# A change to a kernel

A Trainium2 kernel in raw Bass. Each change is traced through the code before it is run; then its result is given, and at the end why.

## The inputs

From the reference program:

~~~python
D_MODEL = 1024
BATCH = 1
SEQ = 512
DEPTH = 2
CTX_LEN = 256
GRID_W = 64
D_MIX = D_MODEL
ML_HEADS = 4
ML_DV = D_MIX // (2 * ML_HEADS)
ML_DK = ML_DV // 2
ML_CHUNK = 64
CONV_W = 5
NA_HEADS = 8
NA_DH = (D_MIX - ML_HEADS * ML_DV) // NA_HEADS
NA_WIN_H = 8
NA_WIN_W = 16
NA_QB = 16
NA_BAND_W = 2 * NA_WIN_W
ROPE_BASE = 10000.0
PEER_HEADS = 8
PEER_NKEYS = 128
PEER_EXPERTS = PEER_NKEYS * PEER_NKEYS
PEER_TOPK = 16
PEER_DKEY = 256
PEER_TB = 128
N_MOD = 6
ML_QK_W = 2 * ML_HEADS * ML_DK
ML_V_W = ML_HEADS * ML_DV
ML_G_W = 4 * ML_HEADS
NA_W = NA_HEADS * NA_DH
D_IN = ML_QK_W + 2 * ML_V_W + ML_G_W + 3 * NA_W
DEEPNORM_ALPHA = (2.0 * DEPTH) ** 0.25
DEEPNORM_BETA = (8.0 * DEPTH) ** -0.25
LN_EPS = 1e-5
kernel_name = 'hybrid_mlstm_natten_peer_dit'
_drawn_inputs = setup_inputs
def setup_inputs(seed: int = 0) -> dict:
    key = jax.random.key(seed)
    ks = jax.random.split(key, 20)
    f32 = jnp.float32
    def nrm(k, shape, scale):
        return scale * jax.random.normal(k, shape, f32)
    L = DEPTH
    gate_base = jnp.repeat(jnp.array([0.0, 3.0, 0.0, 3.0], f32), ML_HEADS)
    return {
        'x': nrm(ks[0], (BATCH, SEQ, D_MODEL), 1.0),
        'c': nrm(ks[1], (BATCH, D_MODEL), 1.0),
        'ctx': nrm(ks[2], (BATCH, CTX_LEN, D_MODEL), 1.0),
        'c_ctx': nrm(ks[3], (D_MODEL,), 1.0),
        'ada_w': nrm(ks[4], (L, D_MODEL, N_MOD * D_MODEL), D_MODEL ** -0.5),
        'ada_b': nrm(ks[5], (L, N_MOD * D_MODEL), 0.02),
        'w_in': nrm(ks[6], (L, D_MODEL, D_IN), D_MODEL ** -0.5),
        'b_gate': gate_base + nrm(ks[7], (L, ML_G_W), 0.1),
        'conv_w': nrm(ks[8], (L, CONV_W, ML_QK_W), CONV_W ** -0.5),
        'ml_norm_w': 1.0 + nrm(ks[9], (L, ML_V_W), 0.1),
        'na_rpb': nrm(ks[10], (L, NA_HEADS, 2 * NA_WIN_H - 1, 2 * NA_WIN_W - 1), 0.1),
        'w_out': nrm(ks[11], (L, D_MIX, D_MODEL), DEEPNORM_BETA * D_MIX ** -0.5),
        'ln1_w': 1.0 + nrm(ks[12], (L, D_MODEL), 0.1),
        'ln1_b': nrm(ks[13], (L, D_MODEL), 0.02),
        'peer_wq': nrm(ks[14], (L, D_MODEL, PEER_HEADS * PEER_DKEY), D_MODEL ** -0.5),
        'peer_keys': nrm(ks[15], (L, PEER_HEADS, 2, PEER_NKEYS, PEER_DKEY // 2), (PEER_DKEY // 2) ** -0.5),
        'peer_up': nrm(ks[16], (L, PEER_EXPERTS, D_MODEL), D_MODEL ** -0.5),
        'peer_down': nrm(ks[17], (L, PEER_EXPERTS, D_MODEL), DEEPNORM_BETA),
        'ln2_w': 1.0 + nrm(ks[18], (L, D_MODEL), 0.1),
        'ln2_b': nrm(ks[19], (L, D_MODEL), 0.02),
    }
def setup_inputs(seed=0):
    import zlib
    import numpy as np
    out = dict(_drawn_inputs(seed))
    spreads = {}
    factors = {'na_rpb': 4.967}
    for name, (base, spread) in spreads.items():
        noise = np.random.default_rng([zlib.crc32(name.encode()), seed]).standard_normal(out[name].shape)
        drawn = base * np.exp(spread * noise) if base else spread * noise
        out[name] = jnp.asarray(drawn.astype(out[name].dtype))
    for name, factor in factors.items():
        out[name] = (out[name] * factor).astype(out[name].dtype)
    return out
~~~

## The kernel

This version passes the check below. Parts that the changes do not touch are left out, as marked.

~~~python
import itertools
from contextlib import ExitStack
import numpy as np
import concourse.bass as bass
from concourse import mybir
F32 = mybir.dt.float32
U32 = mybir.dt.uint32
BF16 = mybir.dt.bfloat16
ALU = mybir.AluOpType
ACT = mybir.ActivationFunctionType
AX = mybir.AxisListType
P = 128
D = 1024
KD = D // P
L = 2
CTX, SEQ = 256, 512
NT, NCT = (CTX + SEQ) // P, CTX // P
T = CTX + SEQ
GRID_W = 64
ROWS = SEQ // GRID_W
MLH, DV, DK = 4, 128, 64
NAH, DH = 8, 64
QB, BAND, WIN = 16, 32, 16
NBAND = GRID_W // QB
BAND_LO = [min(max(b * QB - WIN // 2, 0), GRID_W - BAND) for b in range(NBAND)]
LOC = ROWS * BAND
N_MOD = 6
SH1, SC1, G1, SH2, SC2, G2 = range(N_MOD)
D_IN = 3088
COL_ML, COL_V, COL_O, COL_G, COL_NQ, COL_NK, COL_NV = 0, 512, 1024, 1536, 1552, 2064, 2576
PH, NKEY, TOPK = 8, 128, 16
# ... lines 32 to 40 left out
LEAD = 2
# ... lines 42 to 49 left out
    at, closed, n = {}, {}, ADA_FIRST_JOB
# ... lines 51 to 58 left out
C_ID, C_ROT, C_TRI, C_IOTA, C_KEEP, C_MASK, C_COS, C_SIN, C_END = 0, 128, 256, 512, 528, 528, 1552, 2064, 2576
# ... lines 60 to 83 left out
class Chain:
    def __init__(self, eng, sem, token=None):
        self.eng, self.sem, self.token, self.n = eng, sem, token, 0
# ... lines 87 to 89 left out
        self.eng.wait_ge(self.sem, self.n)
        return ins
    def restart(self):
# ... lines 93 to 104 stand in the diff
        for k in range(KD):
            jobs += [("T", k, "x", "v"), ("T", k, "c", "a")]
        jobs += [("G", 0, "x", "a"), ("G", 0, "c", "a")]
        def ml(c):
            return [("M", c, "x", "a"), ("M", c, "c", "a")]
        jobs += ml(0) + ml(1) + [("X", 0, "x", "v")] + ml(2) + [("R", 0, "x", "v")] + ml(3) + [("R", 1, "x", "v")]
        for kind in "QK":
            for c in range(4):
                jobs += [(kind, c, "x", "va"[c % 2]), (kind, c, "c", "av"[c % 2])]
                if kind == "Q" and c < 2:
                    jobs.append(("R", 2 + c, "x", "v"))
        for t in range(NT):
# ... lines 117 to 123 stand in the diff
    return sum(j[0] == "B" for j in jobs)
def chunk_order(l):
    return [("M", 2), ("M", 3)] + [("K", c) for c in range(4)] if l else [(kind, c) for kind in "MQK" for c in range(4)]
# ... lines 127 to 129 left out
SECTIONS = (COL_NQ, COL_NK, COL_O, COL_NV, COL_V, COL_ML)
BANDS_SECTION = SECTIONS.index(COL_NV)
SLICES = 4
PIECES = 4
CTX_AT = NT - NCT
SCORE_PLAN = {(CTX_AT - 1, 5): ((0,), 5, 13), (CTX_AT - 1, 6): ((1, 2), 0, 16), (CTX_AT - 1, 7): ((3, 4), 0, 16),
              (CTX_AT, 0): ((5, 6, 7), 0, 14), (CTX_AT, 1): ((8, 9, 10), 2, 16), (CTX_AT, 2): ((11, 12, 13), 0, 16),
              (CTX_AT, 3): ((14, 15), 0, 8)}
SCORE_SLOTS = 5
LAST_TURN_AT = 14
TURN_X = (CTX_AT, 3, 8)
# ... lines 141 to 146 stand in the diff
    if (t, h) not in SCORE_PLAN:
        return []
    heads, a, b = SCORE_PLAN[t, h]
# ... lines 150 to 160 left out
    at, kept = {}, {}
# ... lines 162 to 191 left out
SETTLE_AT = ((10, 12, 14), (10, 12), (10, 11, 13))
MODULATE_AT = (11, 14)
MODULATE_EARLY = (1, 3)
SQRT_AT = 14
# ... lines 196 to 205 left out
OUT_BANK = (6, 7)
# ... lines 207 to 209 left out
def turn_items(l):
    pairs, tiles, items = len(attention_pairs(l)), NT - (0 if l < L - 1 else NCT), []
# ... lines 212 to 220 left out
def first_job(jobs, kind):
    return min(n for n, j in enumerate(jobs) if j[0] == kind)
# ... lines 223 to 236 left out
def build(nc, xin, cT, consts, ada_w, ada_b, w_in, wg, bg, convw, ml_norm_w, bias, w_out, ln1, wqT, keysT,
          updown, ln2, mod_d, negm_d, out):
    with ExitStack() as ctx:
        def sb(name, shape, dt=F32):
            return ctx.enter_context(nc.sbuf_tensor(name, shape, dt))
        X = sb("X", [P, NT, D])
        CN = sb("CN", [P, C_KEEP])
# ... lines 244 to 251 left out
        ident = CN[:, C_ID:C_ID + P]
        rot = CN[:, C_ROT:C_ROT + P]
        iota = CN[:, C_IOTA:C_IOTA + TOPK]
        class Region:
            def __init__(self, at=0):
                self.at = at
            def __call__(self, *shape):
                n = int(np.prod(shape))
                v = arena[:, self.at:self.at + n]
                self.at += n
                assert self.at <= ARENA_W, self.at
                if len(shape) == 2:
                    return v.rearrange("p (a b) -> p a b", a=shape[0])
                if len(shape) == 3:
                    return v.rearrange("p (a b c) -> p a b c", a=shape[0], b=shape[1])
                if len(shape) == 4:
                    return v.rearrange("p (a b c d) -> p a b c d", a=shape[0], b=shape[1], c=shape[2])
                return v
# ... lines 270 to 273 left out
        def mod_scalar(l, v, i, cnd):
            return modcol[:, l, 2 * v + i // 4, i % 4, cnd:cnd + 1]
# ... lines 276 to 281 left out
        vband = r(2 * NBAND + NCT, 512)
        vml_at = r.at
        vml = r(NT, MLH, DV + 1)
# ... lines 285 to 321 left out
        uTc = r(KD, CTX)
        raw4 = r(4, 776)
        line_at = [lines_end, r.at, nq_at + 4 * SEQ, vband_at + KD * SEQ, sigo_at]
        assert r.at + T <= mixer_top + KD * T and lines_end + T <= wtok_at + 2 * KD * 512
        r = Region(wtok_at + KD * 512 + KEEP_LOW)
        wv1_at = r.at
        wv1 = r(KD, 512)
        line_at.append(r.at)
        r = Region(r.at + T)
        cvs1 = r(2, 776)
# ... lines 332 to 338 stand in the diff
            return sum(chunk_slot(l, m) == chunk_slot(l, n) for m in range(n))
        def chunk_user(l, n):
            users = [m for m in range(n) if chunk_slot(l, m) == chunk_slot(l, n)]
# ... lines 342 to 377 left out
        for at in (vband_at + MLH * T, line_at[5]):
# ... lines 379 to 473 left out
        psum = ctx.enter_context(nc.psum_tensor("psum", [P, 8, 512], F32))
        ps = [psum[:, i, :] for i in range(8)]
        sems = {}
        def sem(name):
            if name not in sems:
                sems[name] = ctx.enter_context(nc.semaphore(name))
            return sems[name]
# ... lines 481 to 497 left out
        ahead_at, ahead_kept_at = ahead_plan()
# ... lines 499 to 505 left out
        def _(e):
# ... lines 507 to 512 left out
            e.dma_start(X[:], xin.rearrange("(t p) d -> p t d", p=P)).then_inc(sem("x_loaded"), 16)
# ... lines 514 to 516 left out
            for l in range(L):
# ... lines 518 to 521 left out
                if l:
                    e.wait_ge(sem("experts.key_mm"), NT * PH)
                    for j in range(len(SECTIONS) * KD):
                        if j >= SLICES:
                            e.wait_ge(sem("ahead.slice_mm"), j - SLICES + 1)
                        col = SECTIONS[j // KD]
                        e.dma_start(wslice[:, j % SLICES], wv[:, j % KD, col:col + 512]).then_inc(sem(f"ahead.slice_loaded{j % SLICES}"), 16)
                    e.wait_ge(sem("experts.slot_done"), NT * PH * TOPK)
# ... lines 530 to 538 left out
                if l:
                    e.wait_ge(sem("experts.tile_done"), NT)
# ... lines 541 to 553 left out
                def load_negm(d):
                    for o in range(2):
                        e.dma_start(negm[l][d][:, 2 * o:2 * o + 2, :], negm_d[l, d:d + 1, o:MLH:2, :].to_broadcast([P, 2, T])).then_inc(sem(f"mixer.negm_loaded{d}"), 16)
                def load_pairs(d):
                    parts = [(0, NCT * P, T)] if l else ([(0, P, T)] if d == 0 else [(0, 0, P), (1, NCT * P, T)])
                    for s, a, b in parts:
                        for o in range(2):
                            e.dma_start(qe_of[l][d][o * DK:(o + 1) * DK, :, s * P:s * P + b - a],
                                        negm_d[l, d:d + 1, o:MLH:2, a:b].to_broadcast([DK, 2, b - a])).then_inc(sem(f"mixer.pairs_loaded{d}"), 16)
# ... lines 563 to 565 left out
                for n, (kind, c) in enumerate(order):
# ... lines 567 to 575 left out
                    if l and n == 2:
                        e.dma_start(wv1, wv[:, :, COL_V:COL_V + 512]).then_inc(sem("mixer.wtok_loaded0"), 16)
                    if l and n == 3:
                        e.dma_start(wb1, wv[:, :, COL_NV:COL_NV + 512]).then_inc(sem("mixer.wtok_loaded1"), 16)
# ... lines 580 to 583 left out
                if l:
                    store_negm()
                    e.wait_ge(sem("mixer.negm_stored"), 32)
                    e.wait_ge(sem("mixer.proj_mm"), last_job(jobs, "V"))
# ... lines 588 to 591 left out
                if l == 0:
                    e.wait_ge(sem("mixer.negm_stored"), 32)
                    e.wait_ge(sem("mixer.proj_mm"), last_job(jobs, "X"))
# ... lines 595 to 598 left out
                    e.wait_ge(sem("mixer.proj_mm"), last_job(jobs, "V"))
# ... lines 600 to 618 left out
                e.wait_ge(sem("mixer.num_ready"), MLH * (NT - t0))
# ... lines 620 to 654 left out
            for t in range(NT - NCT):
                e.wait_ge(sem("experts.tile_done"), t + 1)
                e.dma_start(out[0, t * P:(t + 1) * P, :], X[:, NCT + t, :]).then_inc(sem("out_stored"), 16)
            e.wait_ge(sem("out_stored"), 16 * (NT - NCT))
        @block.tensor
        def _(e):
# ... lines 661 to 686 left out
            for l in range(L):
                q_ctx = l < L - 1
# ... lines 689 to 721 left out
                def mixing_inputs_ready():
                    for w in "va":
                        e.wait_ge(sem(f"mixer.proj_evac_{w}"), sum(j[3] == w for j in jobs[:first_job(jobs, "B")]))
                    e.wait_ge(sem("mixer.rope_done"), 4)
                    e.wait_ge(sem("mixer.silu_ctx"), 4 if q_ctx else 2)
                def keys_and_scores(x):
                    if l and x == 0:
                        turn_k(TURN_TILES[0])
                        turn_k(TURN_TILES[1])
                    turn_k(TURN_TILES[x + t0])
                    tile_scores(t0 + x)
                def state(x):
# ... lines 734 to 741 left out
                    for d in range(2):
                        for o in range(2):
                            mm = e.matmul(ps[4 + x % 4][o * DK:(o + 1) * DK, d * (DV + 1):(d + 1) * (DV + 1)], kw_of[l][:, d, n, 2 * c + o, :],
                                          vml[:, scan_tile(d, n), 2 * c + o, :], start=True, stop=True)
                    mm.then_inc(sem("mixer.state_mm"), 1)
                n_t = {w: sum(j[3] == w for j in jobs[:first_job(jobs, "G")]) for w in "va"}
                chunk_no = -1
                for n, (kind, i, part, ev) in enumerate(jobs):
                    count[ev] += 1
# ... lines 751 to 756 stand in the diff
                        e.wait_ge(sem("ahead.kept"), PIECES * (len(SECTIONS) - 1) + n - 1)
                    if bank_user(jobs, l, n) is not None:
                        w, val = freed[bank_user(jobs, l, n)]
                        e.wait_ge(sem(f"mixer.proj_evac_{w}"), val)
                    bank = ps[job_bank(jobs, l, n)]
# ... lines 762 to 771 stand in the diff
                            e.wait_ge(sem("mixer.small_loaded"), 144)
                        piece = width // GATE_STRIPS
                        for k in range(KD):
# ... lines 775 to 778 left out
                    elif kind in "MQK":
                        c = chunk_order(l).index((kind, i))
                        e.wait_ge(sem(f"mixer.wch_loaded{chunk_slot(l, c)}"), 16 * (2 if chunk_slot(l, c) == 3 else chunk_rank(l, c) + 1))
                        for k in range(KD):
                            mm = e.matmul(bank[:, 0:width], wch_of(l, c, k), u_cols(l, k, cols.start, cols.stop), start=(k == 0), stop=(k == KD - 1))
                    elif kind == "R":
                        e.wait_ge(sem("mixer.silu_done"), i + 1)
                        mm = e.matmul(bank[:], rot, ysil_of(l, i), start=True, stop=True)
                    elif kind == "X":
                        e.wait_ge(sem("mixer.gates_done"), 1)
                        for a, g in enumerate(gate_lines[l][0:4]):
                            for t in range(NT):
                                o = (a * NT + t) * 8
# ... lines 792 to 823 stand in the diff
                            ada_slice(group, k)
                        if ADA_CLOSED.get(n - 1) == ADA_PER_LAYER:
                            e.wait_ge(sem("mod_row"), ADA_PER_LAYER + 1)
# ... lines 827 to 873 left out
                e.wait_ge(sem("mixer.h_done"), MLH * (NT - t0) - 2)
                keep_clock(ps[4], 3)
                def turn(n):
                    e.wait_ge(sem("mixer.p_ready"), n + 1)
                    if n == 0:
                        e.wait_ge(sem("mixer.bands_placed"), 16 * BAND_DMAS)
                        e.wait_ge(sem("mixer.h_done"), MLH * (NT - t0) - 2)
                    if n == 2:
                        e.wait_ge(sem("mixer.h_done"), MLH * (NT - t0))
                    bank = bank_for(("job", n))
                    for a in range(0 if pairs[n // 2][0] < NBAND else 2, 4):
                        mm = e.transpose(bank[:, a * P:(a + 1) * P], prob[:, n % JOB_SLOTS, a * P:(a + 1) * P], ident)
                    mm.then_inc(sem("mixer.pT_mm"), 1)
                def values(p):
# ... lines 888 to 890 left out
                        e.wait_ge(sem("mixer.o_att"), p - 1)
                    first = 0 if b < NBAND else 2
# ... lines 893 to 899 stand in the diff
                    e.wait_ge(sem("mixer.mlout"), k + 1)
                    bank = bank_for(("tile", k))
                    for h in range(MLH):
                        mm = e.transpose(bank[:, h * P:(h + 1) * P], H[:, t0 + k, h * P:(h + 1) * P], ident)
# ... lines 904 to 965 left out
                def weigh(t, n, k, first=False, last=False):
# ... lines 967 to 970 left out
                    mm.then_inc(sem("experts.slot_done"), 1)
# ... lines 972 to 980 left out
                def unit(t, h, key_head, turn=None):
                    un = t * PH + h
                    for k in range(TOPK):
                        if k == TURN_AT and turn is not None:
                            turn_u(turn)
                        if key_head is not None and KEY_AT <= k < KEY_AT + KD:
                            if k == KEY_AT:
                                e.wait_ge(sem("experts.route_read"), un + LEAD + 2)
                                e.sem_inc(sem("pe_token"), 1)
                            key_score(key_head, ps[2], k - KEY_AT)
                        weigh(t, un * TOPK, k, h == 0 and k == 0 if isinstance(h, int) else False, h == PH - 1 and k == TOPK - 1 if isinstance(h, int) else False)
                def ahead_score(n, k):
                    if k == 0:
                        if n == 0:
                            e.wait_ge(sem("experts.route_read"), CTX_AT * PH + 1)
                        if n >= 2:
                            e.wait_ge(sem("ahead.score_kept"), n - 1)
                        if n == PH:
                            e.wait_ge(sem("experts.uT_ready"), CTX_AT + 2)
                    key_score(n % PH, ps[2 + n % 2], k)
                def turn_x(k):
                    if k == 0:
                        e.wait_ge(sem("experts.tile_done"), CTX_AT)
                    if k >= 2:
                        e.wait_ge(sem("ahead.u_kept"), k - 1)
# ... lines 1006 to 1011 stand in the diff
                        e.wait_ge(sem(f"ahead.slice_loaded{j % SLICES}"), 16 * (j // SLICES + 1))
                    if x == 0 and k == 0:
                        if a < 2:
                            e.wait_ge(sem("ahead.score_kept"), 2 * PH - 1 + a)
                        else:
                            e.wait_ge(sem("ahead.u_kept"), KD - 3 + a)
                    if x == 0 and a == 0:
                        e.wait_ge(sem("ahead.u_kept"), k + 1)
# ... lines 1020 to 1025 stand in the diff
                        mm = e.matmul(bank, w[:, a * P:(a + 1) * P], uTx[:, k, :], start=(k == 0), stop=(k == KD - 1), skip_group_check=True)
                    if a == PIECES - 1:
                        mm.then_inc(sem("ahead.slice_mm"), 1)
                def weigh_quarters(t, n, k, first, last):
                    e.wait_ge(sem("experts.diag_ready"), n + (k + 1))
                    for hf in range(2):
                        for i in range(2):
                            rows, o = slice(64 * i, 64 * i + 64), 64 * (i ^ hf)
                            mm = e.matmul(ps[ACCUMULATORS[t % 2][hf]][o:o + 64, :], diag[rows, k % DIAGS, rows],
                                          ring[k % RING][rows, D + hf * 512:D + (hf + 1) * 512], start=first, stop=last, skip_group_check=True)
                    mm.then_inc(sem("experts.slot_done"), 1)
                def ahead_unit(t, h):
                    un = t * PH + h
                    for k in range(TOPK):
                        if (t, h, k) == (CTX_AT, 0, LAST_TURN_AT):
                            turn_u(CTX_AT + 1)
                        for n, kk in scores_in_slot(t, h, k):
# ... lines 1043 to 1048 stand in the diff
                def folding_unit(h, turn=None):
                    for k in range(TOPK):
                        if k == TURN_AT and turn is not None:
                            turn_u(turn)
                        if k in FOLD_AT:
                            fold(h + LEAD + 1, FOLD_AT.index(k))
# ... lines 1055 to 1089 left out
        def _(e):
# ... lines 1091 to 1095 left out
            for l in range(L):
                q_ctx = l < L - 1
# ... lines 1098 to 1101 left out
                def silu(c):
# ... lines 1103 to 1107 left out
                    if q_ctx or c >= 2:
                        e.activation(mlqk[:, c, 0:CTX], cvs_of(l, c)[:, 0:CTX], ACT.Silu).then_inc(sem("mixer.silu_ctx"), 1)
# ... lines 1110 to 1130 left out
                def gates_exp():
# ... lines 1132 to 1134 left out
                    e.activation(eB, eB, ACT.Exp, scale=-1.0).then_inc(sem("mixer.gates_done"), 1)
                done = 0
                for n, (kind, i, part, ev) in enumerate(jobs):
                    if kind == "B" and l == 0:
                        b = n - first_job(jobs, "B")
                        if b < 3:
                            decays(1, b)
                        elif b < 5:
                            pair_exps(b - 3)
                    if ev != "a":
                        continue
# ... lines 1146 to 1151 stand in the diff
                        e.wait_ge(sem("mixer.rope_done"), 4)
                    e.wait_ge(sem("mixer.proj_mm"), n + 1)
                    if kind == "T":
                        cnd = 1 if part == "x" else 0
                        ins = e.activation(u_cols(l, i, tc.start, tc.stop), bank[:, 0:width], ACT.Identity, scale=mod_scalar(l, SC1, i, cnd),
                                           bias=mod_scalar(l, SH1, i, cnd))
                    elif kind == "G":
                        if i == 0 and part == "x":
# ... lines 1160 to 1186 left out
                    if kind == "G" and part == "c":
# ... lines 1188 to 1190 left out
                        e.activation(lnl, lnl, ACT.Ln, bias=1.0).then_inc(sem("mixer.ln_done"), 1)
# ... lines 1192 to 1216 left out
                if l:
                    e.wait_ge(sem("ahead.kept"), PIECES * len(SECTIONS))
# ... lines 1219 to 1224 left out
                def keep_probT(n):
# ... lines 1226 to 1231 left out
                    e.activation(probT[n % JOB_SLOTS][:, a0:512], bank[:, a0:512], ACT.Copy).then_inc(sem("mixer.pT_ready"), 1)
# ... lines 1233 to 1242 left out
                def head_roots(t):
                    if t == t0:
                        e.wait_ge(sem("eps_set"), 1)
                    e.wait_ge(sem("mixer.h_done"), MLH * (t - t0 + 1))
                    e.activation(rstd[:, t * MLH:(t + 1) * MLH], stat[:, t * MLH:(t + 1) * MLH, 1], ACT.Sqrt, bias=epsc[:, 0:1]).then_inc(sem("mixer.hsd"), 1)
# ... lines 1248 to 1259 left out
                for p in range(len(pairs) + 1):
# ... lines 1261 to 1272 left out
                    if k is not None:
# ... lines 1274 to 1276 left out
                        e.activation(mixT[:, mix_at(l, t), 0:MLH, :], bank.rearrange("p (h t) -> p h t", h=MLH), ACT.Copy).then_inc(sem("mixer.mlT_evac"), 1)
                meet(e, "act")
                nt = NT - t0
                def root_first(m):
                    e.wait_ge(sem("experts.var1"), m + 1)
                    e.activation(sd[:, 0:1], mv[:, 1:2], ACT.Sqrt, bias=epsc[:, 0:1]).then_inc(sem("experts.sd1"), 1)
                def fold_out(h, q):
                    n, c, j = 4 * h + q, 2 * h + q // 2, q % 2
                    e.wait_ge(sem("experts.wk_mm"), n + 1)
                    e.activation(wk[:, c, 4 * j:4 * j + 4, :], ps[6 + n % 2][:, :].rearrange("p (k n) -> p k n", k=4), ACT.Copy).then_inc(sem("experts.wk_evac"), 1)
# ... lines 1287 to 1298 left out
                def root(t):
                    e.wait_ge(sem("experts.var2"), t + 1)
                    e.sem_inc(sem("act_token"), 1)
                    e.activation(sd2[:, 0:1], mv2[:, 1:2], ACT.Sqrt, bias=epsc[:, 0:1]).then_inc(sem("experts.sd2"), 1)
                def make_diag(un, k, own_slot):
                    e.wait_ge(sem("experts.act_done"), un * TOPK + (k + 1))
                    e.activation(weights[:, k:k + 1], acts[:, k:k + 1], ACT.Copy, scale=gate_all[:, bass.ds(own_slot * TOPK + k, 1)]).then_inc(sem("experts.weight"), 1)
                    e.wait_ge(sem("experts.weight"), un * TOPK + (k + 1))
                    if not (isinstance(un, int) and un * TOPK + k < DIAGS):
                        e.wait_ge(sem("experts.slot_done"), un * TOPK + (k + 1 - DIAGS))
                    e.activation(diag[:, k % DIAGS, :], ident, ACT.Copy, scale=weights[:, k:k + 1]).then_inc(sem("experts.diag_ready"), 1)
                def keep_score(n):
                    e.wait_ge(sem("experts.key_mm"), CTX_AT * PH + n + 1)
                    if SCORE_SLOTS <= n < PH:
                        e.wait_ge(sem("experts.route_read"), CTX_AT * PH + n - SCORE_SLOTS + 2)
                    e.activation(kept_score(n), ps[2 + n % 2][:, 0:2 * NKEY].rearrange("p (f n) -> p f n", f=2), ACT.Copy).then_inc(sem("ahead.score_kept"), 1)
                def keep_x(k):
# ... lines 1316 to 1321 stand in the diff
                    if SECTIONS[x] == COL_NQ:
                        ins = e.activation(nq_grid(l + 1, a), bank.rearrange("p (r b c) -> p r b c", r=ROWS, b=NBAND), ACT.Copy, scale=DH ** -0.5)
                    elif SECTIONS[x] == COL_NK:
                        ins = e.activation(nk[:, a, CTX:T], bank, ACT.Copy)
                    elif SECTIONS[x] == COL_V:
                        e.wait_ge(sem("experts.route_read"), (CTX_AT + 1) * PH + VML_SCORES + 1)
                        ins = e.activation(vml[:, NCT + a, :, 0:DV], bank.rearrange("p (h d) -> p h d", h=MLH), ACT.Copy)
                    elif SECTIONS[x] == COL_O:
                        ins = e.activation(sigo[:, NCT + a, :], bank, ACT.Copy)
                    elif SECTIONS[x] == COL_NV:
                        ins = e.activation(vlat1[:, a, :], bank, ACT.Copy)
                    else:
                        ins = e.activation(raw4[:, a, 262:262 + SEQ], bank, ACT.Copy)
                    ins.then_inc(sem("ahead.kept"), 1)
                def beside(t, h, k):
                    at = slot_number(t, h, k)
                    for n in scores_kept_at.get(at, ()):
                        keep_score(n)
                    if (t, h, k) == (CTX_AT, 1, 0):
# ... lines 1341 to 1348 stand in the diff
                    if k == 0:
                        e.wait_ge(sem("experts.gate_ready"), un + 1)
                    make_diag(un, k, own_slot)
                def opening_unit():
                    for k in range(EARLY, TOPK):
                        slot(0, k, PH - LEAD)
                        if k in FOLD_EVAC_AT:
                            fold_out(LEAD + 1, FOLD_EVAC_AT.index(k))
                        if k == OPEN_EXP_AT:
                            gate_exp(1, PH - LEAD + 1)
                def unit(t, h, route, own_slot, settled=None, folded=None, turned=None, ahead=False):
                    un = t * PH + h
                    for k in range(TOPK):
                        slot(un, k, own_slot)
                        if isinstance(un, int) and un == 1 and k == 0:
                            gate_exp(LEAD, 0)
                        if ahead:
                            beside(t, h, k)
                        if folded is not None and k in FOLD_EVAC_AT:
# ... lines 1368 to 1374 stand in the diff
                def tile(t, more):
                    first, last = t == 0, PH - 1
# ... lines 1377 to 1383 stand in the diff
                            unit(t, h, True, (h - LEAD) % PH, None, h + LEAD + 1, turned if h == TURN_UNIT else None)
                    else:
                        unit(t, 0, True, PH - LEAD)
                        unit(t, 1, True, PH - LEAD + 1, t - 1)
                        with e.Fori(2, TURN_UNIT) as h:
                            unit(t, h, True, h - LEAD)
                        unit(t, TURN_UNIT, True, TURN_UNIT - LEAD, turned=turned)
                    if q_ctx and t == CTX_AT - 1:
# ... lines 1392 to 1398 left out
                    if not more:
                        if q_ctx:
                            e.wait_ge(sem("experts.slot_done"), NT * PH * TOPK)
# ... lines 1402 to 1405 left out
                    if not first:
                        e.wait_ge(sem("experts.tile_done"), t)
                        e.sem_inc(sem("act_token"), 1)
                    e.wait_ge(sem("experts.slot_done"), (t + 1) * PH * TOPK)
# ... lines 1410 to 1438 left out
        def _(e):
            e.memset(epsc[:], EPS).then_inc(sem("eps_set"), 1)
            meet(e, "pool")
            for l in range(L):
                q_ctx = l < L - 1
# ... lines 1444 to 1469 left out
                def add_bias(n):
                    group, size = bias_group(n)
                    e.wait_ge(sem(f"mixer.masks_loaded{group}"), 16 * size)
                    e.dma_start(biasb[n], bias[l, n // 2][:, 4 * (n % 2):4 * (n % 2) + 4, :], accum_op=ALU.add).then_inc(sem(f"bias_added{group}"), 16)
# ... lines 1474 to 1499 left out
                for k in range(TOPK):
                    if k % RING == 0:
                        e.wait_ge(sem("experts.idx_ready"), k // RING + 1)
                    if k < MIX_SLOTS:
                        turned = min(2 * (k + 1) - t0, nt)
                        if turned > 0:
                            e.wait_ge(sem("experts.y_ready"), turned)
# ... lines 1507 to 1510 left out
                    if k >= RING:
                        e.wait_ge(sem("experts.slot_done"), k + 1 - RING)
                    gather(k)
                with e.Fori(1, nt * PH) as un:
                    for k in range(TOPK):
                        if k % RING == 0:
                            e.wait_ge(sem("experts.idx_ready"), un * 2 + (k // RING + 1))
                            e.sem_inc(sem("pool_token"), 1)
# ... lines 1519 to 1524 stand in the diff
            lc = Chain(e, sem("dve_loop_chain"), sem("dve_restarts"))
            e.memset(sT32[:], 0.0).then_inc(sem("sT32_zero"), 1)
# ... lines 1527 to 1546 left out
            for l in range(L):
                q_ctx = l < L - 1
# ... lines 1549 to 1556 left out
                def conv(c):
                    lo = 0 if (q_ctx or c >= 2) else 260
                    for part in "xc":
                        if ("M", c, part, "a") in jobs:
                            e.wait_ge(sem("mixer.proj_evac_a"), evac_no[jobs.index(("M", c, part, "a"))])
                    if c >= 2:
                        e.wait_ge(sem("mixer.silu_done"), c - 1)
                    if l:
                        e.wait_ge(sem("ahead.kept"), PIECES * len(SECTIONS))
# ... lines 1566 to 1656 left out
                for n, (kind, i, part, ev) in enumerate(jobs):
# ... lines 1658 to 1720 left out
                        scale_q(0)
                    if ev != "v":
                        continue
# ... lines 1724 to 1729 stand in the diff
                    if kind == "T":
                        cnd = 1 if part == "x" else 0
                        ins = e.tensor_scalar(u_cols(l, i, tc.start, tc.stop), bank[:, 0:width], mod_scalar(l, SC1, i, cnd), mod_scalar(l, SH1, i, cnd), ALU.mult, ALU.add)
                    elif kind == "X":
                        ins = e.tensor_copy(gcol, bank[:, 0:4 * NT * 8])
                    elif kind == "R":
# ... lines 1736 to 1738 left out
                        straight, turned = (mlqk[:, i, CTX:T], raw4[:, i, 0:SEQ]) if l else (rt[:, 0, :], rt[:, 1, :])
# ... lines 1740 to 1757 left out
                e.memset(vml[:, :, :, DV:DV + 1].rearrange("p a b c -> p (a b) c"), 1.0).then_inc(sem("mixer.ones_set"), 1)
# ... lines 1759 to 1767 left out
                def head_rows(g):
# ... lines 1769 to 1789 left out
                    for x in range(2):
                        e.bn_aggr(stat[:, j * MLH + h + x, :], bns[:, x, :]).then_inc(sem("mixer.h_done"), 1)
# ... lines 1792 to 1827 left out
                for g in range(groups):
# ... lines 1829 to 1834 left out
                    if g == groups - 2:
                        e.wait_ge(sem("mixer.bands_placed"), 16 * BAND_DMAS)
                        e.wait_ge(sem("mixer.num_ready"), MLH * (NT - t0))
# ... lines 1838 to 1881 left out
                if True:
# ... lines 1883 to 1885 left out
                    def route(un, slot, bank=2):
                        if q_ctx and isinstance(un, int) and un >= CTX_AT * PH:
                            e.wait_ge(sem("ahead.score_kept"), un - CTX_AT * PH + 1)
# ... lines 1889 to 1965 left out
                    def opening_unit():
                        lc.restart()
                        steps = itertools.chain(route(1, PH - LEAD + 1, 5), route(LEAD, 0))
                        next(steps)
                        for k in range(EARLY, TOPK):
                            dot(0, k)
                            for _ in range(4):
                                next(steps, None)
                            if k % RING == RING - 1:
                                stage_index(PH - LEAD + 1, k // RING)
                            if k == OPEN_NORM_AT:
                                gate_norm(1, PH - LEAD + 1)
                        assert next(steps, None) is None
                    def unit(t, h, next_slot, route_next, more_steps, more_at):
                        un = t * PH + h
                        lc.restart()
                        steps = route(un + LEAD, h) if route_next else iter(())
                        for k in range(TOPK):
                            dot(un, k)
                            if isinstance(un, int) and un == 1 and k == OPEN_LAST_NORM_AT:
                                gate_norm(LEAD, 0)
                            if k % RING == RING - 1:
                                stage_index(next_slot, k // RING)
                            for _ in range(3):
                                next(steps, None)
                            if k in more_at:
                                next(more_steps, None)
                            if k == EXP_AT:
                                assert next(steps, None) is None
                            if k == NORM_AT and route_next:
                                gate_norm(un + LEAD, h)
# ... lines 1997 to 2007 left out
                    def settle(t, late, direct=False):
# ... lines 2009 to 2011 left out
                        if direct:
                            sums = [ps[x] for x in ACCUMULATORS[t % 2]]
                            e.wait_ge(sem("experts.tile_done"), t)
                            e.wait_ge(sem("experts.slot_done"), (t + 1) * PH * TOPK)
# ... lines 2016 to 2045 left out
                        e.sem_inc(sem("experts.tile_done"), 1)
# ... lines 2047 to 2049 left out
                    def tile(t, more, first):
                        if not first:
                            lc.restart()
                            e.wait_ge(sem("experts.dot_done"), t * PH * TOPK)
# ... lines 2054 to 2065 stand in the diff
                                unit(t, h, h - 1, more or h < PH - LEAD, iter(()), ())
                        else:
                            unit(t, 3, 2, True, moving, MODULATE_AT)
                            assert next(settling, None) is None and next(moving, None) is None
                            with e.Fori(4, PH - LEAD) as h:
                                unit(t, h, h - 1, True, iter(()), ())
                            if q_ctx and t == CTX_AT - 1:
# ... lines 2073 to 2151 left out
~~~

## The check

Each version is built for the chip and then run in the instruction-level simulator with its race detector on. The run must end, and the outputs must be finite and agree with the reference within bounds. A version can fail by a data race, a semaphore race, a deadlock, NaN or inf, wrong values, a read of memory that it has not written, or a refusal by the build. The simulator fills memory that was never written with NaN and refuses most reads of bytes that still belong to an earlier tile.

## Change 1, to the kernel above

~~~diff
--- before.py
+++ after.py
@@ -93,12 +93,13 @@
         self.eng.sem_inc(self.token, 1)
         self.eng.sem_clear(self.sem)
         self.n = 0
+CTX_AHEAD = NCT - 1
 def proj_jobs(l):
     jobs = []
     if l:
         jobs += [("T", k, "c", "va"[k % 2]) for k in range(KD)]
         jobs += [("G", 0, "x", "a"), ("G", 0, "c", "a")]
-        jobs += [("M", 2, "c", "a"), ("M", 3, "c", "a")] + [("V", t, "c", "va"[t % 2]) for t in range(NCT)]
+        jobs += [("M", 2, "c", "a"), ("M", 3, "c", "a")] + [("V", t, "c", "a") for t in range(NCT - CTX_AHEAD, NCT)]
         jobs += [("R", 0, "x", "v"), ("R", 1, "x", "v"), ("K", 0, "c", "a"), ("K", 1, "c", "a"),
                  ("X", 0, "x", "v"), ("K", 2, "c", "a"), ("R", 2, "x", "v"), ("K", 3, "c", "a"), ("R", 3, "x", "v")]
     else:
@@ -117,7 +118,7 @@
             jobs.append(("V", t, "x", "va"[t % 2]))
         for t in range(NT):
             jobs.append(("O", t, "x", "a"))
-    for t in range(NCT) if l else list(range(NCT, NT)) + list(range(NCT)):
+    for t in range(NCT - CTX_AHEAD, NCT) if l else list(range(NCT, NT)) + list(range(NCT)):
         jobs.append(("B", t, "x", "v" if l else "va"[t % 2]))
     return jobs
 def value_jobs(jobs):
@@ -141,6 +142,10 @@
 FIRST_AHEAD = (CTX_AT, 4, 2)
 AHEAD_TWO = (5, 12)
 SECTION_GAP = 2
+CTX_SECTIONS = (COL_NV, COL_V)
+SETTLE_CTX_AT = ((10, 11, 12, 13, 14, 15), (1, 3), ())
+CTX_SQRT_AT = 15
+TURN_CTX = (CTX_AT + 1, 1, 5)
 def slot_number(t, h, k):
     return (t * PH + h) * TOPK + k
 def scores_in_slot(t, h, k):
@@ -332,7 +337,9 @@
         gate_lines.append([Region(at)(T)[0:8, :] for at in line_at])
         wb1 = wtok[:, 0]
         vlat1 = Region()(NT - NCT, 512)
-        assert (NT - NCT) * 512 <= 4 * T
+        u_first = Region((NT - NCT) * 512)(KD, P)
+        assert (NT - NCT) * 512 + KD * P <= 4 * T
+        values_first = [X[:, 0, 512 * x:512 * x + 512] for x in range(len(CTX_SECTIONS))]
         def chunk_slot(l, n):
             return (0, 1, 3, 2, 0, 1)[n] if l else n % 3
         def chunk_rank(l, n):
@@ -751,6 +758,7 @@
                     freed.append((ev, count[ev]))
                     if l and n == 0:
                         e.wait_ge(sem("experts.acc_free"), NT)
+                        e.wait_ge(sem("ahead.u_kept"), 2 * KD + len(CTX_SECTIONS))
                         keep_clock(ps[0], 4)
                         e.wait_ge(sem("experts.tile_done"), NT)
                     if l and 2 <= n < 2 + PIECES:
@@ -762,10 +770,12 @@
                     cols = slice(CTX, T) if part == "x" else slice(0, CTX)
                     width = SEQ if part == "x" else CTX
                     if kind == "T":
-                        tiles = range(NCT, NT) if part == "x" else range(NCT)
+                        tiles = range(NCT, NT) if part == "x" else range(CTX_AHEAD if l else 0, NCT)
                         for a, t in enumerate(tiles):
                             mm = e.transpose(bank[:, a * P:(a + 1) * P], X[:, t, i * P:(i + 1) * P], ident)
                     elif kind == "G":
+                        if l and part == "c":
+                            e.wait_ge(sem("ahead.ctx_copied"), 2)
                         if i == 0 and part == "x":
                             e.wait_ge(sem("mixer.proj_evac_v"), n_t["v"])
                             e.wait_ge(sem("mixer.proj_evac_a"), n_t["a"])
@@ -792,32 +802,34 @@
                                 mm = e.transpose(bank[:, o:o + 8], g[:, t * P:(t + 1) * P], ident[0:8, 0:8])
                     elif kind in "VO":
                         s = "VO".index(kind)
-                        if i == 0:
+                        if i == (CTX_AHEAD if l else 0):
                             e.wait_ge(sem(f"mixer.wtok_loaded{s}"), 16)
                         wt = wv1 if l else wtok[:, s]
                         for k in range(KD):
                             mm = e.matmul(bank[:], u_cols(l, k, i * P, (i + 1) * P), wt[:, k, :], start=(k == 0), stop=(k == KD - 1))
                     else:
-                        if i == (0 if l else NCT):
+                        if i == (CTX_AHEAD if l else NCT):
                             e.wait_ge(sem("mixer.wtok_loaded1" if l else "mixer.wtok_loaded0"), 16 if l else 32)
                         wt = wb1 if l else wtok[:, 0]
                         for k in range(KD):
-                            if k == KD // 2 and n - first_job(jobs, "B") == (1 if l else 4):
-                                keys_and_scores(2 if l else 4)
+                            if k == KD // 2 and l:
+                                mixing_inputs_ready()
+                                keys_and_scores(0)
+                                keys_and_scores(1)
+                            if k == KD // 2 and l == 0 and n - first_job(jobs, "B") == 4:
+                                keys_and_scores(4)
                             mm = e.matmul(bank[:], u_cols(l, k, i * P, (i + 1) * P), wt[:, k, :], start=(k == 0), stop=(k == KD - 1),
                                           skip_group_check=True)
                     mm.then_inc(sem("mixer.proj_mm"), 1)
                     if kind == "B":
                         b = n - first_job(jobs, "B")
-                        if b == 0:
-                            mixing_inputs_ready()
                         if l == 0:
+                            if b == 0:
+                                mixing_inputs_ready()
                             if b < 5:
                                 keys_and_scores(b if b < 4 else 5)
-                        elif b == 0:
-                            for x in range(2):
-                                keys_and_scores(x)
                         else:
+                            keys_and_scores(2)
                             keys_and_scores(3)
                     if l == 0:
                         for group, k in ADA_AT.get(n, ()):
@@ -893,7 +905,8 @@
                     for a in range(first, 4):
                         vt = 2 * b + a if a < 2 else 2 * NBAND + a - 2
                         for o in (0, DH):
-                            mm = e.matmul(ps[OUT_BANK[p % 2]][o:o + DH, 0:P], vband[:, vt, c * P + o:c * P + o + DH],
+                            vals = values_first[CTX_SECTIONS.index(COL_NV)] if l and vt == 2 * NBAND else vband[:, vt, :]
+                            mm = e.matmul(ps[OUT_BANK[p % 2]][o:o + DH, 0:P], vals[:, c * P + o:c * P + o + DH],
                                           probT[(2 * p + o // DH) % JOB_SLOTS][:, a * P:(a + 1) * P], start=(a == first), stop=(a == 3))
                     mm.then_inc(sem("mixer.o_mm"), 1)
                 def turn_mlstm(k):
@@ -1006,6 +1019,10 @@
                     for a in range(NT - NCT):
                         mm = e.transpose(ps[4 + k % 2][:, a * P:(a + 1) * P], X[:, NCT + a, k * P:(k + 1) * P], ident)
                     mm.then_inc(sem("ahead.turned"), 1)
+                def turn_first(k):
+                    if k == 0:
+                        e.wait_ge(sem("experts.tile_done"), CTX_AT + 1)
+                    e.transpose(ps[k // 4][:, (k % 4) * P:(k % 4 + 1) * P], X[:, 0, k * P:(k + 1) * P], ident).then_inc(sem("ahead.turned"), 1)
                 def section_mm(x, k, a):
                     j = x * KD + k
                     if a == 0:
@@ -1020,6 +1037,10 @@
                     if x >= 1 and k == 0:
                         e.wait_ge(sem("ahead.kept"), PIECES * (x - 1) + a + 1)
                     bank, w = ps[2 + a][:], wslice[:, j % SLICES, :]
+                    if SECTIONS[x] in CTX_SECTIONS and a == PIECES - 1:
+                        if k == 0:
+                            e.wait_ge(sem("ahead.u_kept"), 2 * KD)
+                        e.matmul(ps[CTX_SECTIONS.index(SECTIONS[x])][:], u_first[:, k, :], w, start=(k == 0), stop=(k == KD - 1), skip_group_check=True)
                     if SECTIONS[x] in (COL_V, COL_O, COL_NV):
                         mm = e.matmul(bank, uTx[:, k, a * P:(a + 1) * P], w, start=(k == 0), stop=(k == KD - 1), skip_group_check=True)
                     else:
@@ -1043,6 +1064,8 @@
                             ahead_score(n, kk)
                         if (t, h) == TURN_X[0:2] and 0 <= k - TURN_X[2] < KD:
                             turn_x(k - TURN_X[2])
+                        if (t, h) == TURN_CTX[0:2] and 0 <= k - TURN_CTX[2] < KD:
+                            turn_first(k - TURN_CTX[2])
                         for x, y, a in ahead_at.get(slot_number(t, h, k), ()):
                             section_mm(x, y, a)
                         (weigh_quarters if t >= CTX_AT else weigh)(t, un * TOPK, k, h == 0 and k == 0, h == PH - 1 and k == TOPK - 1)
@@ -1146,6 +1169,8 @@
                     bank = ps[job_bank(jobs, l, n)]
                     width = SEQ if part == "x" else CTX
                     tc = slice(CTX, T) if part == "x" else slice(0, CTX)
+                    if l and kind == "T":
+                        tc, width = slice(CTX_AHEAD * P, CTX), CTX - CTX_AHEAD * P
                     if kind == "M" and part == "x" and i >= 2:
                         e.wait_ge(sem("mixer.conv_done"), i - 1)
                     if kind in "VO" and l == 0:
@@ -1316,6 +1341,14 @@
                     e.wait_ge(sem("ahead.turned"), k + 1)
                     e.activation(uTx[:, k, :], ps[4 + k % 2][:], ACT.Identity, scale=mod_scalar(l + 1, SC1, k, 1),
                                  bias=mod_scalar(l + 1, SH1, k, 1)).then_inc(sem("ahead.u_kept"), 1)
+                def keep_first(k):
+                    e.wait_ge(sem("ahead.turned"), KD + k + 1)
+                    e.activation(u_first[:, k, :], ps[k // 4][:, (k % 4) * P:(k % 4 + 1) * P], ACT.Identity, scale=mod_scalar(l + 1, SC1, k, 0),
+                                 bias=mod_scalar(l + 1, SH1, k, 0)).then_inc(sem("ahead.u_kept"), 1)
+                def keep_first_values(x):
+                    e.wait_ge(sem("ahead.slice_mm"), KD * (x + 1))
+                    at = CTX_SECTIONS.index(SECTIONS[x])
+                    e.activation(values_first[at], ps[at][:], ACT.Copy).then_inc(sem("ahead.u_kept"), 1)
                 def keep_piece(x, a):
                     e.wait_ge(sem("ahead.slice_mm"), KD * (x + 1))
                     bank = ps[2 + a][:]
@@ -1341,8 +1374,13 @@
                         keep_uT(CTX_AT + 1)
                     if 0 <= at - slot_number(*TURN_X) - 1 < KD:
                         keep_x(at - slot_number(*TURN_X) - 1)
+                    if 0 <= at - slot_number(*TURN_CTX) - 1 < KD:
+                        keep_first(at - slot_number(*TURN_CTX) - 1)
                     if at in ahead_kept_at:
-                        keep_piece(*ahead_kept_at[at])
+                        x, a = ahead_kept_at[at]
+                        keep_piece(x, a)
+                        if a == PIECES - 1 and SECTIONS[x] in CTX_SECTIONS:
+                            keep_first_values(x)
                 def slot(un, k, own_slot):
                     e.wait_ge(sem("experts.dot_done"), un * TOPK + (k + 1))
                     e.activation(acts[:, k:k + 1], dots[:, k:k + 1], ACT.Gelu_apprx_tanh).then_inc(sem("experts.act_done"), 1)
@@ -1368,7 +1406,7 @@
                             fold_out(folded, FOLD_EVAC_AT.index(k))
                         if k == EXP_AT and route:
                             gate_exp(un + LEAD, h)
-                        if k == SQRT_AT and settled is not None:
+                        if k == (CTX_SQRT_AT if ahead and h == 0 else SQRT_AT) and settled is not None:
                             root(settled)
                         if k == TURNED_AT and turned is not None:
                             keep_uT(turned)
@@ -1377,7 +1415,7 @@
                     turned = t + 1 if more else None
                     if q_ctx and t >= CTX_AT:
                         for h in range(PH):
-                            unit(t, h, more or h < PH - LEAD, (h - LEAD) % PH, t - 1 if h == 1 else None, ahead=True)
+                            unit(t, h, more or h < PH - LEAD, (h - LEAD) % PH, t - 1 if h == (0 if t > CTX_AT else 1) else None, ahead=True)
                     elif first:
                         opening_unit()
                         for h in range(1, PH - LEAD - 1):
@@ -1519,6 +1557,12 @@
                         e.wait_ge(sem("experts.slot_done"), un * TOPK + (k + 1 - RING))
                         e.sem_inc(sem("pool_token"), 1)
                         gather(k)
+                if q_ctx:
+                    e.wait_ge(sem("ahead.slice_mm"), KD * len(SECTIONS))
+                    e.wait_ge(sem("ahead.u_kept"), 2 * KD + len(CTX_SECTIONS))
+                    e.tensor_copy(vml[:, 0, :, 0:DV], values_first[CTX_SECTIONS.index(COL_V)].rearrange("p (h d) -> p h d", h=MLH)).then_inc(sem("ahead.ctx_copied"), 1)
+                    e.wait_ge(sem("experts.slot_done"), NT * PH * TOPK)
+                    e.tensor_copy(uTc[:, :, 0:P], u_first[:]).then_inc(sem("ahead.ctx_copied"), 1)
         @block.vector
         def _(e):
             ch = Chain(e, sem("dve_chain"))
@@ -1724,6 +1768,8 @@
                     bank = ps[job_bank(jobs, l, n)]
                     width = SEQ if part == "x" else CTX
                     tc = slice(CTX, T) if part == "x" else slice(0, CTX)
+                    if l and kind == "T":
+                        tc, width = slice(CTX_AHEAD * P, CTX), CTX - CTX_AHEAD * P
                     if kind == "B" or (kind == "V" and l == 0):
                         e.wait_ge(sem("mixer.rope_done"), 4)
                     e.wait_ge(sem("mixer.proj_mm"), n + 1)
@@ -2054,12 +2100,13 @@
                             lc.link(e.tensor_copy(u, u_next))
                         settling = iter(()) if first else settle(t - 1, of_ctx(t - 1))
                         moving = modulate(t + 1, of_ctx(t + 1)) if more else iter(())
+                        settle_at = SETTLE_CTX_AT if q_ctx and t > CTX_AT else SETTLE_AT
                         if q_ctx and t >= CTX_AT:
-                            unit(t, 0, PH - 1, True, itertools.chain(moving, settling), (MODULATE_EARLY if more else ()) + SETTLE_AT[0])
+                            unit(t, 0, PH - 1, True, itertools.chain(moving, settling), (MODULATE_EARLY if more else ()) + settle_at[0])
                         else:
-                            opening_unit() if first else unit(t, 0, PH - 1, True, settling, SETTLE_AT[0])
-                        unit(t, 1, 0, True, settling, SETTLE_AT[1])
-                        unit(t, 2, 1, True, settling, SETTLE_AT[2])
+                            opening_unit() if first else unit(t, 0, PH - 1, True, settling, settle_at[0])
+                        unit(t, 1, 0, True, settling, settle_at[1])
+                        unit(t, 2, 1, True, settling, settle_at[2])
                         if q_ctx and t >= CTX_AT:
                             assert next(settling, None) is None and next(moving, None) is None
                             for h in range(3, PH):
~~~

### Trace

1. Hunks in order.
- `CTX_AHEAD = 1`. Layer 1 drops job V 0 and job B 0, and V 1 moves to "a".
- New constants: `CTX_SECTIONS`, `SETTLE_CTX_AT`, `CTX_SQRT_AT`, `TURN_CTX = (5, 1, 5)`.
- `u_first` is arena floats 2048 to 3072. `values_first` is the two halves of `X[:, 0, :]`.
- Tensor, layer 1: waits on `ahead.u_kept` 18 and `ahead.ctx_copied` 2, T transposes one tile, and scores move around the single B.
- `values` reads `values_first[0]` for `vt == 8`.
- `turn_first` writes ps[0] and ps[1]. `section_mm` adds a matmul into ps[0] or ps[1].
- Scalar: T columns 128 to 256, `keep_first`, `keep_first_values`, the earlier root.
- GpSimd: two copies into `vml` and `uTc`.
- Vector: T columns, and the settle schedule of tile 5.

2. Space. `u_first` ends at 2048 + 8·128 = 3072 = 4·768, so the new assert holds with equality. Who else uses floats 2048 to 3072 during the experts is left out. In layer 1, if `mlqk` starts there, rows 2 and 3 would overlap. Those rows need `("M", 2, "c")` and `("M", 3, "c")`, which follow G c, which waits for `ctx_copied` 2, so the copy of `u_first` comes first.

3. Settle schedule. The old counts are 3 + 2 + 3 = 8 steps and the new ones 6 + 2 + 0 = 8. For t = 5 `moving` is `iter(())`, so the chain loses none. Does the vector engine stall on `sd2`? Formerly steps 1 to 5 came no later than (5,1,12), before the scalar root at (5,1,14). A wait on `sd2` in step 5 would have blocked dot 13 and hung the passing code, so that wait lies in step 6 or later. Step 6 is now at (5,0,15), after dot 15. The scalar engine's `slot(un, 15)` needs only that dot and older slots, then `root(4)` runs. No cycle here.

4. `turn_first(0)` waits `tile_done >= 5`. With eight steps the settle of tile 4 is meant to end at (5,1,3), two slots before (5,1,5). The yields inside `settle` are left out. The eight-step total is unchanged, and no printed line contradicts the placement.

5. Is section 3 reached before `u_kept` 16? A unit holds 18 pieces if k = 5 and 12 take two and the gap is two slots. From (4,4,2), section 0 ends at (4,5,13). Section 1 runs (4,6,0) to (4,7,12), section 2 runs (4,7,15) to (5,1,11), and section 3 opens at (5,1,14). `turn_first(7)` is at (5,1,12) and `keep_first(7)` at (5,1,13). The wait `2 * KD` in section 3 is therefore met by scalar work that does not depend on it. The planner body is left out; this reconstruction uses its constants.

6. Owners of banks 0 and 1 in tile 5. `turn_x` uses banks 4 and 5 in tile 4 and the fold uses 6 and 7 in tile 0, so the even accumulators must be 0 and 1 if scores hold 2 and 3. Tile 5 would then accumulate in 6 and 7. The `tile_done` wait covers the old sums of tile 4.

7. Order inside banks 0 and 1. The write is `e.transpose(ps[k // 4][:, (k % 4) * P:...]` with no wait for k = 1 to 7. The read is `e.activation(u_first[:, k, :], ps[k // 4][:, ...]`, behind `wait_ge(ahead.turned, KD + k + 1)`. For k = 0 the tensor engine writes bank 0 columns 0 to 127 at slot 5 and `turned` becomes 9. At scalar slot 6 `keep_first(0)` reads them once 9 is reached. At tensor slot 6 `turn_first(1)` writes columns 128 to 255 of the same bank, in all four quadrants.

8. Does another chain order that pair? Before `turn_first(1)` the tensor engine has passed weigh 5, which needs `diag_ready` for slot 5. `keep_first(0)` comes on the scalar queue after the diag of slot 6. Nothing makes tensor slot 6 wait for it: weigh 6 follows `turn_first(1)` on the queue. In the other direction, `keep_first(0)` needs only `turned` 9, not 10. The scalar engine may also run several diags ahead. The two are unordered.

9. A middle trip: write k = 3 and read k = 2 share bank 0 in the same way. At k = 4 the write moves to bank 1, so read 3 and write 4 are apart. The last trip, write 7 against read 6, shares bank 1. `turn_x`, by contrast, alternates `ps[4 + k % 2]` and waits `ahead.u_kept`. The bytes of the pair are disjoint, but the Trainium skill says that a TensorE write and a ScalarE read of one bank and quadrant at the same moment collide even on disjoint columns, and that guards must go by bank.

10. Values. Section 3 writes ps[0] only after `u_kept` 16, so those reads are over. `keep_first_values` waits `slice_mm` 32 and 40. The transposes read `X[:, 0]` earlier on the same tensor queue as the slice matmuls, which closes the overwrite of X. The layer 1 `u_kept` 18 wait covers both the reuse of ps[0] by `keep_clock` and the later `values` read.

11. GpSimd copies. All operands are SBUF, which that engine may touch. The vml copy waits `u_kept` 18 and `slice_mm` 48; the `uTc` copy waits all `slot_done`. G c waits for both increments before any read of columns 0 to 127. The `ones_set` memset writes column DV only, disjoint from the copy.

12. Layer 1 jobs. T writes columns 128 to 256, V 1 and B 1 read them, and the G wait supplies the rest. `mixing_inputs_ready` moved to k = 4 of B but still precedes the key work. The waits inside `tile_scores` are left out.

13. Weighing. The values, slot counts and reuse waits hold on the printed lines. The open fault is the unordered scalar read and tensor write in banks 0 and 1. It needs no rare data, but pacing by the dots keeps the pair usually apart in time, so detection depends on order being judged by bank. A bank conflict is the likeliest first failure; a pass remains quite possible.

Verdict before the run: it fails with a data race (chance of passing: 47 in 100).

### Result

The version failed with a data race.

~~~text
PsumBankConflict: PSUM bank conflict (core 0): Activation READ(psum) and the earlier PE WRITE(psum) both use PSUM bank 0, partitions 0-31, and nothing orders them: the earlier instruction is PE instruction #3639 and engine Activation is only synchronized with PE instructions through #3632.
Prior Instruction I-5299 :  PE Matmult out=[dt.float32@psum_set+128:[[4096, 128], [1, 128]]] in=[dt.float32@CN_set:[[528, 128], [1, 128]], dt.float32@X_set+128:[[6144, 128], [1, 128]]] start_tensor_calc=True stop_tensor_calc=True is_transpose=True tile_size=(128, 128) tile_position=(0, 0)  update:S[ahead.turned]++1
Current Instruction I-14680 : ACT Activation wait:S[ahead.turned]>=9 out=[dt.float32@arena_set+2048:[[46176, 128], [1, 128]]] in=[dt.float32@psum_set:[[4096, 128], [1, 128]], dt.float32@modcol_set+32:[[64, 128], [1, 1]], dt.float32@modcol_set+48:[[64, 128], [1, 1]], 0] func=ActivationFunctionType.Identity  update:S[ahead.u_kept]++1
~~~

## Trying a fix

Steps 7 and 8 found this fault: the unordered write is `turn_first(1)`, PE #3639, at `psum_set+128`; the read is `keep_first(0)`, whose `ahead.turned` >= 9 covers PE only through #3632. Alternating banks and waiting on `ahead.u_kept` supplies the order for every k.

~~~diff
--- before.py
+++ after.py
@@ -1023,5 +1023,7 @@
                     if k == 0:
                         e.wait_ge(sem("experts.tile_done"), CTX_AT + 1)
-                    e.transpose(ps[k // 4][:, (k % 4) * P:(k % 4 + 1) * P], X[:, 0, k * P:(k + 1) * P], ident).then_inc(sem("ahead.turned"), 1)
+                    if k >= 2:
+                        e.wait_ge(sem("ahead.u_kept"), KD + k - 1)
+                    e.transpose(ps[k % 2][:, 0:P], X[:, 0, k * P:(k + 1) * P], ident).then_inc(sem("ahead.turned"), 1)
                 def section_mm(x, k, a):
                     j = x * KD + k
@@ -1344,5 +1346,5 @@
                 def keep_first(k):
                     e.wait_ge(sem("ahead.turned"), KD + k + 1)
-                    e.activation(u_first[:, k, :], ps[k // 4][:, (k % 4) * P:(k % 4 + 1) * P], ACT.Identity, scale=mod_scalar(l + 1, SC1, k, 0),
+                    e.activation(u_first[:, k, :], ps[k % 2][:, 0:P], ACT.Identity, scale=mod_scalar(l + 1, SC1, k, 0),
                                  bias=mod_scalar(l + 1, SH1, k, 0)).then_inc(sem("ahead.u_kept"), 1)
                 def keep_first_values(x):
~~~

Write k and read k - 1 now use different banks, and write k waits for count 8 + (k - 2) + 1, which read k - 2 supplies. That read stands one slot earlier on the scalar queue, as in `turn_x`, so no cycle appears. The counts 16 and 18 are unchanged. The remaining risk lies in parts never reached: the GpSimd copies, the layer 1 score order and arena overlaps in left-out lines. Chance of passing: 77 in 100.

The patched version passed the check.

The pass confirms the pair in banks 0 and 1 as the fault; the patched version was not run on a chip. The patch cures it. It gives up the packed layout and the unpaced transposes: transpose k, from 2 on, now waits for evacuation k - 2. Keeping `ps[k // 4]` and waiting on `ahead.u_kept` for `KD + k` from k = 1 would also order the pair; that form was not run. Neither half of the patch was tested alone, and by the printed lines neither is enough: with the banks alternated but no wait, write k and read k - 2 share a bank unordered, and with the patch's wait but `ps[k // 4]`, write k and read k - 1 do.

## Why change 1 failed

The deciding rule is in the message and in the Trainium skill's PSUM page: accesses of two engines must be ordered by bank and quadrant, disjoint columns included. The page measured `PSUM_COLLISION` and wrong reads for this pairing, so a chip would be harmed whenever the two overlap. Before the change these lines did not exist; `turn_x` had its alternating banks and its `u_kept` wait.

The trace in hindsight. The forecast was right, by the true cause; steps 7 and 8 decided it.

One false step is step 1, which says "V 1 moves to "a"". The old `"va"[t % 2]` already gave "a" for t = 1; the change only drops V 0, which was on "v".

Step 6 on the accumulators, step 5 on the planner and step 4 on the yields of `settle` rest on left-out lines. The patched version keeps the settle schedule, the `u_first` copies and the layer 1 jobs, so its pass answers for the simulator whether these hold together. The remark in step 13 that the pair is "usually apart in time" is a guess that no run shows.

To carry over. When a change packs several TensorE outputs into one PSUM bank and another engine evacuates each as it lands, check that the evacuation of one block is ordered against the write of the next block in that bank wherever the two touch a common quadrant, not only against its own write.
